# A change to a kernel

A Trainium2 kernel in Tile. Each change is traced through the code before it is run; then its result is given, and at the end why.

## The inputs

From the reference program:

~~~python
D_MODEL = 2048
BATCH = 1
SEQ = 256
DEPTH = 2
BRANCH_WIDTH = D_MODEL // 2
N_BRANCHES = 3
RET_HEADS = 4
RET_WIDTH = BRANCH_WIDTH
RET_HEAD_DIM = RET_WIDTH // RET_HEADS
RET_CHUNK = 128
RET_ROPE_BASE = 10000.0
POOL_WINDOWS = (2, 4, 8, 16)
POOL_GROUPS = len(POOL_WINDOWS)
POOL_WIDTH = BRANCH_WIDTH
POOL_GROUP_DIM = POOL_WIDTH // POOL_GROUPS
ATT_HEAD_DIM = 128
ATT_WIDTH = BRANCH_WIDTH
ATT_Q_HEADS = ATT_WIDTH // ATT_HEAD_DIM
ATT_KV_HEADS = ATT_Q_HEADS // 4
ATT_KV_WIDTH = ATT_KV_HEADS * ATT_HEAD_DIM
ATT_WINDOW = 128
ATT_BLOCK = 128
ROPE_THETA = 500000.0
ROPE_DIMS = ATT_HEAD_DIM // 4
RMS_EPS = 1e-6
NEG_BIG = -1e30
IN_SIZES = (RET_WIDTH, RET_WIDTH, RET_WIDTH, RET_WIDTH,
            POOL_WIDTH, POOL_WIDTH,
            ATT_WIDTH, ATT_KV_WIDTH, ATT_KV_WIDTH, ATT_WIDTH,
            N_BRANCHES * D_MODEL)
IN_WIDTH = sum(IN_SIZES)
kernel_name = "hybrid_retention_pool_swa_encoder"
_drawn_inputs = setup_inputs
def setup_inputs(seed: int = 0) -> dict:
    key = jax.random.key(seed)
    ks = jax.random.split(key, 14)
    f32 = jnp.float32
    D = D_MODEL
    nrm = jax.random.normal
    base = np.log(-np.log1p(-(2.0 ** (-5.0 - np.arange(RET_HEADS))))).astype(np.float32)
    base = jnp.asarray(base)[None, :]
    return {
        "x": nrm(ks[0], (BATCH, SEQ, D), f32),
        "norm_g": 1.0 + 0.02 * nrm(ks[1], (DEPTH, D), f32),
        "w_in": nrm(ks[2], (DEPTH, D, IN_WIDTH), f32) * (D ** -0.5),
        "ret_decay_fwd": base + 0.1 * nrm(ks[3], (DEPTH, RET_HEADS), f32),
        "ret_decay_bwd": base + 0.1 * nrm(ks[4], (DEPTH, RET_HEADS), f32),
        "pool_w": nrm(ks[5], (DEPTH, POOL_GROUPS, POOL_GROUP_DIM, POOL_GROUP_DIM), f32) * (POOL_GROUP_DIM ** -0.5),
        "pool_scale": 1.0 + 0.02 * nrm(ks[6], (DEPTH, POOL_WIDTH), f32),
        "attn_q_gain": 1.0 + 0.02 * nrm(ks[7], (DEPTH, ATT_HEAD_DIM), f32),
        "attn_k_gain": 1.0 + 0.02 * nrm(ks[8], (DEPTH, ATT_HEAD_DIM), f32),
        "attn_sink": 0.5 * nrm(ks[9], (DEPTH, ATT_Q_HEADS), f32),
        "w_ret": nrm(ks[10], (DEPTH, RET_WIDTH, D), f32) * (RET_WIDTH ** -0.5),
        "w_pool": nrm(ks[11], (DEPTH, POOL_WIDTH, D), f32) * (POOL_WIDTH ** -0.5),
        "w_att": nrm(ks[12], (DEPTH, ATT_WIDTH, D), f32) * (ATT_WIDTH ** -0.5),
        "w_out": nrm(ks[13], (DEPTH, D, D), f32) * (D ** -0.5),
    }
def setup_inputs(seed=0):
    import zlib
    import numpy as np
    out = dict(_drawn_inputs(seed))
    spreads = {}
    factors = {'pool_scale': 7.294, 'attn_q_gain': 8.0, 'attn_k_gain': 8.0, 'attn_sink': 8.0}
    for name, (base, spread) in spreads.items():
        noise = np.random.default_rng([zlib.crc32(name.encode()), seed]).standard_normal(out[name].shape)
        drawn = base * np.exp(spread * noise) if base else spread * noise
        out[name] = __import__('jax').numpy.asarray(drawn.astype(out[name].dtype))
    for name, factor in factors.items():
        out[name] = (out[name] * factor).astype(out[name].dtype)
    return out
~~~

## The kernel

This version passes the check below. Parts that the changes do not touch are left out, as marked.

~~~python
import math
from contextlib import ExitStack
import concourse.bass as bass
import concourse.tile as tile
from concourse import mybir
from concourse._compat import with_exitstack
from concourse.masks import make_identity
F32 = mybir.dt.float32
F32R = mybir.dt.float32r
AF = mybir.ActivationFunctionType
ALU = mybir.AluOpType
AX = mybir.AxisListType
PSUM = bass.MemoryType.PSUM
P = 128
S = 256
D = 2048
KD = D // P
DEPTH = 2
W = 1024
KW = W // P
RH = 4
RD = 256
AH = 8
AD = 128
EPS = 1e-6
NEG = -1e30
OFF = {"rq": 0, "rk": 1024, "rv": 2048, "rg": 3072, "pv": 4096, "pg": 5120, "aq": 6144, "akv": 7168, "ag": 7680, "mg": 8704}
POOL_W = (2, 4, 8, 16)
PAD = 8
N_SLOTS = 25
N_RAW, N_HI, N_LO = 4, 4, 3
N_WAKE = 9
def _plan():
    def n_tiles(name, l, c0, nk):
        return [(name, l, k2 * 256, c0, 2, 512) for k2 in range(nk // 2)]
    def t_tiles(l, c0):
        return [("w_in", l, k4 * 512, c0, 4, 256) for k4 in range(KD // 4)]
    plan = []
    for l in range(DEPTH):
        plan += n_tiles("w_in", l, OFF["akv"], KD)
        for j in range(2):
            plan += n_tiles("w_in", l, OFF["aq"] + j * 512, KD)
        for j in range(4):
            plan += t_tiles(l, OFF["ag"] + j * 256)
        for h in range(RH):
            plan += t_tiles(l, OFF["rq"] + h * RD) + t_tiles(l, OFF["rk"] + h * RD)
        for part in ("rv", "rg"):
            for j in range(2):
                plan += n_tiles("w_in", l, OFF[part] + j * 512, KD)
        for g in range(4):
            plan += t_tiles(l, OFF["pv"] + g * 256)
        for g in range(4):
            plan += t_tiles(l, OFF["pg"] + g * 256)
            if g == 2:
                plan.append(("pool_w", l, 0, 0, 4, 256))
        for b, name in ((2, "w_att"), (0, "w_ret"), (1, "w_pool")):
            for c in range(4):
                plan += n_tiles("w_in", l, OFF["mg"] + b * D + c * 512, KD)
                if b == 2 and c == 0:
                    plan.append(("pool_w", l, 512, 0, 4, 256))
                plan += n_tiles(name, l, c * 512, KW)
        for c in range(4):
            plan += n_tiles("w_out", l, c * 512, KD)
    return plan
class Side:
    def __init__(self):
        self.live = []
    def start(self, gen):
        task = Task(gen)
        self.live.append(task)
        return task
    def tick(self):
        for task in list(self.live):
            task.step()
            if task.done:
                self.live.remove(task)
class Task:
    def __init__(self, gen):
        self.gen, self.wait, self.value, self.done = gen, 0, None, False
    def step(self):
        self.wait -= 1
        if self.wait > 0:
            return
        try:
            self.wait = next(self.gen)
        except StopIteration as end:
            self.value, self.done = end.value, True
# ... lines 88 to 90 left out
def kernel_body(
# ... lines 92 to 101 left out
    attn_sink: bass.AP,
    c_rope: bass.AP,
    c_arope: bass.AP,
    c_mask: bass.AP,
# ... lines 106 to 108 left out
):
    nc = tc.nc
    cp = ctx.enter_context(tc.tile_pool(name="cp", bufs=1))
    wp = ctx.enter_context(tc.tile_pool(name="wp", bufs=1))
    sp = ctx.enter_context(tc.tile_pool(name="sp", bufs=1))
    ps_a = ctx.enter_context(tc.tile_pool(name="ps_a", bufs=2, space=PSUM))
    ps_m = ctx.enter_context(tc.tile_pool(name="ps_m", bufs=4, space=PSUM))
    uid = [0]
    def nm(s):
        uid[0] += 1
        return f"{s}_{uid[0]}"
    def slot(shape, dt, s):
        return sp.tile(shape, dt, tag="S", name=nm(s), bufs=N_SLOTS)
    def half(shape, s):
        return sp.tile(shape, F32, tag="S2", name=nm(s), bufs=7)
    def held(shape, s):
        return sp.tile(shape, F32, tag="G", name=nm(s), bufs=8)
    def tiny(shape, s):
        return sp.tile(shape, F32, tag="T", name=nm(s), bufs=24)
    def per_layer(shape, s):
        return cp.tile(shape, F32, tag=s, name=nm(s), bufs=1)
    def acc(s):
        return ps_a.tile([P, 2, 512], F32, tag="acc", name=nm(s))
    def mix(s):
        return ps_m.tile([P, 512], F32, tag="mix", name=nm(s))
    side = Side()
    start, tick = side.start, side.tick
    def need(task):
        if not isinstance(task, Task):
            return task
        if isinstance(task, First) and not task.done:
            task.step()
        while not task.done:
            tick()
        return task.value
    def until(task):
        while not task.done:
            yield 1
        return task.value
    plan = _plan()
    raws, his, los = [], [], []
    used = [0]
    def load_to(n):
        while len(raws) < min(n, len(plan)):
            i = len(raws)
            kk, w = plan[i][4:]
            raw = wp.tile([P, kk, w], F32, tag="raw", name=nm("raw"), bufs=N_RAW)
            if i == 0:
                for k in range(kk):
                    nc.sync.dma_start(out=raw[:, k], in_=weight_tiles[i][:, k * w:(k + 1) * w])
            else:
                nc.sync.dma_start(out=raw.rearrange("p k e -> p (k e)"), in_=weight_tiles[i])
            raws.append(raw)
    def hi_to(n):
        while len(his) < min(n, len(plan)):
            i = len(his)
            hi = wp.tile(list(raws[i].shape), F32R, tag="whi", name=nm("whi"), bufs=N_HI)
            if i == 0:
                for k in range(hi.shape[1]):
                    nc.vector.tensor_copy(hi[:, k], raws[i][:, k])
            else:
                nc.scalar.copy(hi, raws[i])
            his.append(hi)
    def lo_to(n):
        while len(los) < min(n, len(plan)):
            i = len(los)
            lo = wp.tile(list(raws[i].shape), F32R, tag="wlo", name=nm("wlo"), bufs=N_LO)
            if i == 0:
                for k in range(lo.shape[1]):
                    nc.vector.tensor_sub(lo[:, k], raws[i][:, k], his[i][:, k].bitcast(F32))
            else:
                nc.vector.tensor_sub(lo, raws[i], his[i].bitcast(F32))
            los.append(lo)
    def weights():
        i = used[0]
        used[0] += 1
        ahead = min(i, 1) if i < 6 else N_LO - 1
        hi_to(i + ahead + 1)
        lo_to(i + ahead + 1)
        load_to(len(los) + N_RAW)
        hi_to(i + ahead + (1 if ahead < N_LO - 1 else 2))
        return his[i], los[i]
    xa = cp.tile([P, 2, D], F32, name="xa")
    xr = x.rearrange("b (t p) d -> p (b t) d", p=P)
    def load_x(c0, n):
        nc.sync.dma_start(out=xa[:, :, c0:c0 + n], in_=xr[:, :, c0:c0 + n])
    ones = cp.tile([P, P], F32, name="ones")
    nc.vector.memset(ones, 1.0)
    cols = cp.tile([P, 48], F32, name="cols")
    xts = []
    def load_xt(n):
        while len(xts) < n:
            k2 = len(xts)
            xt = slot([P, 2, S], F32, "xt")
            (nc.scalar if 0 < k2 < 4 else nc.sync).dma_start(out=xt, in_=x_t[:, 2 * k2:2 * k2 + 2])
            xts.append(xt)
    nc.scalar.dma_start(out=cols, in_=columns)
    load_xt(1)
# ... lines 207 to 211 left out
    ident = cp.tile([P, P], F32, name="ident")
    make_identity(nc, ident)
    nhalf = cp.tile([P, 16], F32, name="nhalf")
    nc.vector.memset(nhalf, -0.5)
    def g_col(l, k):
        return cols[:, l * KD + k:l * KD + k + 1]
    def ps_col(l, k):
        return cols[:, 32 + l * KW + k:32 + l * KW + k + 1]
    rope = cp.tile([P, 2, S], F32, name="rope")
    arope = cp.tile([P, 2, 2, 32], F32, name="arope")
    mask = cp.tile([P, 2, S], F32, name="mask")
    inv = cp.tile([P, 4, S], F32, name="inv")
    gains = cp.tile([P, 2, DEPTH, AD], F32, name="gains")
    sink = cp.tile([P, DEPTH * AH], F32, name="sink")
    nsink = cp.tile([P, DEPTH * AH], F32, name="nsink")
    dec = cp.tile([P, 2, DEPTH * RH], F32, name="dec")
    lgd = cp.tile([P, 2, DEPTH * RH], F32, name="lgd")
    def rest_task():
        yield 3
        for c in range(4):
            load_x(c * 512, 512)
            yield 1
        nc.sync.dma_start(out=gains[:, 0], in_=attn_q_gain.partition_broadcast(P))
        nc.sync.dma_start(out=gains[:, 1], in_=attn_k_gain.partition_broadcast(P))
        yield 1
        nc.sync.dma_start(out=rope, in_=c_rope)
        yield 1
        nc.sync.dma_start(out=arope, in_=c_arope)
        nc.sync.dma_start(out=mask, in_=c_mask)
        nc.sync.dma_start(out=sink, in_=attn_sink.rearrange("l h -> (l h)").partition_broadcast(P))
        yield 2
        nc.sync.dma_start(out=dec[:, 0], in_=ret_decay_fwd.rearrange("l h -> (l h)").partition_broadcast(P))
        nc.sync.dma_start(out=dec[:, 1], in_=ret_decay_bwd.rearrange("l h -> (l h)").partition_broadcast(P))
        nc.sync.dma_start(out=inv, in_=c_inv.partition_broadcast(P))
        yield 8
        nc.vector.tensor_scalar(nsink, sink, -1.0, None, ALU.mult)
    def split(dst_hi, dst_lo, src, scale=None):
        if scale is None:
            nc.scalar.copy(dst_hi, src)
            nc.vector.tensor_sub(dst_lo, src, dst_hi.bitcast(F32))
        else:
            nc.scalar.activation(dst_hi, src, AF.Copy, scale=scale)
            nc.vector.scalar_tensor_tensor(dst_lo, src, scale, dst_hi.bitcast(F32), ALU.mult, ALU.subtract)
    def gemm_n(act, nk, early=False):
        pt = [mix("pn0"), mix("pn1")] if early else acc("pn")
        n2 = nk // 2
        kept = []
        def products(k2, a2, hi, lo, t):
            ts = slice(t * P, (t + 1) * P)
            order = [(kk, ai, w) for kk in range(2) for ai, w in ((0, hi), (0, lo), (1, hi))]
            if k2 == 0:
                order.sort(key=lambda o: o[2] is lo)
            for n, (kk, ai, w) in enumerate(order):
                nc.tensor.matmul(pt[t] if early else pt[:, t, :], lhsT=a2[:, kk, ai, ts], rhs=w[:, kk], start=k2 == 0 and n == 0, stop=k2 == n2 - 1 and n == 5)
        def first_products(a2, hi, lo):
            for ai, w in ((0, hi), (1, hi), (0, lo)):
                for kk in range(2):
                    for t in range(2):
                        nc.tensor.matmul(pt[:, t, :], lhsT=a2[:, kk, ai, t * P:(t + 1) * P], rhs=w[:, kk], start=ai == 0 and w is hi and kk == 0, stop=False)
        for k2 in range(n2):
            if used[0] == 0:
                hi_to(1)
                a2 = need(act[0])
                hi, lo = weights()
                need(act[1])
                first_products(a2, hi, lo)
                tick()
                continue
            a2 = need(act[k2])
            hi, lo = weights()
            if k2 + 1 < n2 and isinstance(act[k2 + 1], First):
                need(act[k2 + 1])
            products(k2, a2, hi, lo, 0)
            if early and k2 >= n2 - 2:
                kept.append((k2, a2, hi, lo, 1))
            else:
                products(k2, a2, hi, lo, 1)
            if k2 + 1 < n2:
                tick()
        for args in kept:
            products(*args)
        return pt
    def gemm_t(act):
        pt = acc("pt")
        for k4 in range(KD // 4):
            hi, lo = weights()
            for kk in range(4):
                k = k4 * 4 + kk
                a = need(act[k // 2])[:, k % 2]
                for e in range(2):
                    es = slice(e * P, (e + 1) * P)
                    def big(start, stop):
                        nc.tensor.matmul(pt[:, e, :], lhsT=hi[:, kk, es], rhs=a.rearrange("p h n -> p (h n)"), start=start, stop=stop)
                    def small():
                        nc.tensor.matmul(pt[:, e, 0:S], lhsT=lo[:, kk, es], rhs=a[:, 0, :], start=False, stop=False)
                    if k == 0:
                        big(True, False)
# ... lines 309 to 315 left out
    def summed(pt):
        b = half([P, 2, S], "tb")
        nc.scalar.copy(b, pt[:, :, S:2 * S])
        yield 1
        s = half([P, 2, S], "ts")
        nc.vector.tensor_add(s, pt[:, :, 0:S], b)
        return s, b
    def transposed(blocks, s):
        pt = mix(s)
        for i, b in enumerate(blocks):
            nc.tensor.transpose(pt[:, i * P:(i + 1) * P], b, ident)
        return pt
    def mm3(ps, a, b, first, last):
        nc.tensor.matmul(ps, lhsT=a[0], rhs=b[0], start=first, stop=False)
        nc.tensor.matmul(ps, lhsT=a[0], rhs=b[1], start=False, stop=False)
        nc.tensor.matmul(ps, lhsT=a[1], rhs=b[0], start=False, stop=last)
    def split_t(pt, s):
        o = slot([P, 2, 2, S], F32R, s)
        split(o[:, :, 0, :], o[:, :, 1, :], pt.rearrange("p (i n) -> p i n", i=2))
        return o
    def rsqrt(dst, src, n):
        nc.gpsimd.tensor_tensor(out=dst, in0=src, in1=nhalf[:, 0:n], op=ALU.pow)
    def ht_turn(k2):
        return transposed([xa[:, t, (k2 * 2 + i) * P:(k2 * 2 + i + 1) * P] for i in range(2) for t in range(2)], "pht")
    def ht_split(l, k2, pt):
        ht = slot([P, 2, 2, S], F32R, "ht")
        for i in range(2):
            nc.scalar.activation(ht[:, i, 0, :], pt[:, i * S:(i + 1) * S], AF.Copy, scale=g_col(l, k2 * 2 + i))
        for i in range(2):
            nc.vector.scalar_tensor_tensor(ht[:, i, 1, :], pt[:, i * S:(i + 1) * S], g_col(l, k2 * 2 + i), ht[:, i, 0, :].bitcast(F32), ALU.mult, ALU.subtract)
        return ht
    def stats(ss, c, ts=(0, 1)):
        for t in ts:
            junk = half([P, 512], "junk")
            nc.scalar.activation(junk, xa[:, t, c * 512:(c + 1) * 512], AF.Square, accum_out=ss[:, t, c:c + 1])
    def first_ht(k2):
        return ht_split(0, k2, xts[k2].rearrange("p k n -> p (k n)"))
        yield
    def scales_task(ss):
        yield 1
        st = tiny([P, 2], "st")
        nc.vector.reduce_sum(st, ss, axis=AX.X)
        ms = tiny([P, 2], "ms")
        nc.vector.tensor_scalar(ms, st, 1.0 / D, EPS, ALU.mult, ALU.add)
        rstd = per_layer([P, 2], "rstd")
        rsqrt(rstd, ms, 2)
        yield 1
        rs2 = per_layer([P, 2], "rs2")
        nc.vector.tensor_tensor(rs2, rstd, rstd, ALU.mult)
        nc.vector.tensor_scalar(rs2, rs2, 1.0 / AD, None, ALU.mult)
        dgs = []
        for t in range(2):
            dg = half([P, P], "dg")
            nc.vector.tensor_scalar(dg, ident, rstd[:, t:t + 1], None, ALU.mult)
            dgs.append(dg)
        tok.update(rstd=rstd, rs2=rs2)
        yield 1
        prb = mix("prb")
        for t in range(2):
            nc.tensor.matmul(prb[:, t * P:(t + 1) * P], lhsT=ones, rhs=dgs[t], start=True, stop=True)
        yield 1
        rbc = per_layer([P, S], "rbc")
        nc.vector.tensor_copy(rbc, prb[:, 0:S])
        rrope = per_layer([P, 2, S], "rrope")
        nc.vector.tensor_tensor(rrope, rope, rbc[:, None, :].to_broadcast([P, 2, S]), ALU.mult)
        tok.update(rbc=rbc, rrope=rrope)
    tok = {}
    def first_scales(ss):
        yield 5
        for c in range(4):
            stats(ss, c)
            if c < 3:
                yield 1
        return (yield from scales_task(ss))
    def wake():
        junk = tiny([P, 2], "junk0")
        nc.scalar.activation(junk, ones[:, 0:2], AF.Copy, scale=ones[:, 0:1])
        pw = mix("pw")
        for i in range(N_WAKE):
            nc.tensor.matmul(pw[:, 0:P], lhsT=ones, rhs=ones, start=True, stop=True)
    ht = [First(first_ht(k2)) for k2 in range(KD // 2)]
# ... lines 397 to 399 left out
    for l in range(DEPTH):
        def sc(t):
            return tok["rstd"][:, t:t + 1]
        def gate_task(pt):
            s, sg = yield from summed(pt)
            nc.vector.tensor_tensor(s, s, tok["rbc"][:, None, :].to_broadcast([P, 2, S]), ALU.mult)
            nc.scalar.activation(sg, s, AF.Sigmoid)
            yield 1
            o = held([P, 2, S], "silu")
            nc.vector.tensor_tensor(o, s, sg, ALU.mult)
            return o
        def qk_task(pt, nh, which):
            sq = slot([P, 2, nh, AD], F32, "sq")
            src = pt[:, :, 0:nh * AD]
# ... lines 414 to 445 left out
        def kv_task(pt):
            while "rs2" not in tok:
                yield 1
            av = slot([P, 2, 2, 2 * AD], F32R, "av")
            for t in range(2):
                split(av[:, t, 0, :], av[:, t, 1, :], pt[:, t, 2 * AD:4 * AD], sc(t))
            return av
# ... lines 453 to 459 left out
        aq = []
# ... lines 461 to 489 left out
        scale = AD ** -0.5
        def attend_task(h, ut):
            yield 1 + 5 * h
            yield from until(agt[3])
# ... lines 494 to 533 left out
        def rot_task(pt):
            s, b = yield from summed(pt)
            ta = half([P, 2, S], "ta")
            nc.vector.tensor_tensor(ta, s, tok["rrope"][:, 0:1, :].to_broadcast([P, 2, S]), ALU.mult)
            nc.vector.tensor_tensor(b, s, tok["rrope"][:, 1:2, :].to_broadcast([P, 2, S]), ALU.mult)
            yield 1
            nc.vector.tensor_tensor(ta[:, 0], ta[:, 0], b[:, 1], ALU.subtract)
            nc.vector.tensor_tensor(ta[:, 1], ta[:, 1], b[:, 0], ALU.add)
            o = slot([P, 2, 2, S], F32R, "rot")
            split(o[:, :, 0, :], o[:, :, 1, :], ta)
            return o
# ... lines 545 to 560 left out
        ut_att = []
        attention = [start(attend_task(h, ut_att)) for h in range(AH)]
        scts = []
        for h in range(RH):
# ... lines 565 to 568 left out
            scts.append(start(scores_task(h, qt, kt)))
        def rv_task(pt, outs):
            yield 1
            for t in range(2):
                v = slot([P, 2, 512], F32R, "rv")
                split(v[:, 0], v[:, 1], pt[:, t], sc(t))
                outs.append(v)
# ... lines 576 to 579 left out
        for task in attention:
            need(task)
        def rg_task(pt):
            sgs = []
            for t in range(2):
                sg = half([P, 512], "sgr")
                nc.scalar.activation(sg, pt[:, t], AF.Sigmoid, scale=sc(t))
                sgs.append(sg)
            yield 1
            g = slot([P, 2, 512], F32, "rg")
            for t in range(2):
                nc.vector.scalar_tensor_tensor(g[:, t], pt[:, t], sc(t), sgs[t], ALU.mult, ALU.mult)
            return g
        def retain_task(h, rg_t):
            yield 1 + 2 * (h % 2)
            yield from until(rv_t)
            sct = yield from until(scts[h])
            rg = yield from until(rg_t)
            pro = mix("pro")
            hs = slice((h % 2) * RD, (h % 2 + 1) * RD)
            for nt in range(2):
                ns = slice(nt * P, (nt + 1) * P)
                for mt in range(2):
                    v = rv[(h // 2) * 2 + mt]
                    mm3(pro[:, nt * S:(nt + 1) * S], (sct[:, mt, 0, ns], sct[:, mt, 1, ns]), (v[:, 0, hs], v[:, 1, hs]), mt == 0, mt == 1)
            yield 1
            s2 = tiny([P, 2], "s2")
            for nt in range(2):
                junk = half([P, S], "junk2")
                nc.scalar.activation(junk, pro[:, nt * S:(nt + 1) * S], AF.Square, accum_out=s2[:, nt:nt + 1])
            yield 1
            m2 = tiny([P, 2], "m2")
            nc.vector.tensor_scalar(m2, s2, 1.0 / RD, EPS * RD, ALU.mult, ALU.add)
            rr = tiny([P, 2], "rr")
            rsqrt(rr, m2, 2)
            yield 1
            u = half([P, 2, S], "ur")
            for nt in range(2):
                nc.vector.scalar_tensor_tensor(u[:, nt], pro[:, nt * S:(nt + 1) * S], rr[:, nt:nt + 1], rg[:, nt, hs], ALU.mult, ALU.mult)
            yield 1
            pu = transposed([u[:, nt, i * P:(i + 1) * P] for i in range(2) for nt in range(2)], "pu")
            yield 1
            return split_t(pu, "utr")
        ut_ret = []
        for j in range(2):
            rg_t = start(rg_task(gemm_n(ht, KD)))
            tick()
            ut_ret += [start(retain_task(2 * j + i, rg_t)) for i in range(2)]
        def pooled_task(g, pt):
            s, _ = yield from summed(pt)
            yield 1
            L = S + 2 * PAD
            u = slot([P, 2, L], F32, "up")
            nc.vector.memset(u[:, :, 0:PAD], 0.0)
            nc.vector.memset(u[:, :, PAD + S:L], 0.0)
            nc.vector.tensor_tensor(u[:, :, PAD:PAD + S], s, tok["rbc"][:, None, :].to_broadcast([P, 2, S]), ALU.mult)
            cur = u
            a, b = 0, L
            d = 0
            for i in range(g + 1):
                nx = slot([P, 2, L], F32, "win")
                if i == 0:
                    a += 1
                    nc.vector.tensor_tensor(nx[:, :, a:b], cur[:, :, a:b], cur[:, :, a - 1:b - 1], ALU.add)
                    d = 1
                else:
                    a += d
                    b -= d
                    nc.vector.tensor_tensor(nx[:, :, a:b], cur[:, :, a - d:b - d], cur[:, :, a + d:b + d], ALU.add)
                    d *= 2
                cur = nx
                if i % 2 == 0:
                    yield 1
            m = half([P, 2, S], "pm")
            nc.vector.tensor_tensor(m, cur[:, :, PAD:PAD + S], inv[:, g:g + 1, :].to_broadcast([P, 2, S]), ALU.mult)
            nc.vector.tensor_tensor(m, m, u[:, :, PAD:PAD + S], ALU.subtract)
            o = slot([P, 2, 2, S], F32R, "pt")
            nc.scalar.copy(o[:, :, 0, :], m)
            yield 1
            nc.vector.tensor_sub(o[:, :, 1, :], m, o[:, :, 0, :].bitcast(F32))
            return o
        def pool_out_task(g, py):
            yield 1
            y = half([P, 2, S], "y")
            for e in range(2):
                nc.vector.scalar_tensor_tensor(y[:, e], py[:, e * S:(e + 1) * S], ps_col(l, 2 * g + e), pgt[g].value[:, e], ALU.mult, ALU.mult)
            ut = slot([P, 2, 2, S], F32R, "utp")
            nc.scalar.copy(ut[:, :, 0, :], y)
            yield 1
            nc.vector.tensor_sub(ut[:, :, 1, :], y, ut[:, :, 0, :].bitcast(F32))
            return ut
        def pool_out(g2):
            hi, lo = weights()
            tasks = []
            for gi in range(2):
                g = 2 * g2 + gi
                p = need(pools[g])
                py = mix("py")
                for e in range(2):
                    es = slice(e * P, (e + 1) * P)
                    for dt in range(2):
                        r = gi * 2 + dt
                        mm3(py[:, e * S:(e + 1) * S], (hi[:, r, es], lo[:, r, es]), (p[:, dt, 0, :], p[:, dt, 1, :]), dt == 0, dt == 1)
                need(pgt[g])
                tasks.append(start(pool_out_task(g, py)))
            tick()
            return tasks
        pools, pgt, ut_pool = [], [], []
        for g in range(4):
            pools.append(start(pooled_task(g, gemm_t(ht))))
            tick()
        for g in range(4):
            pgt.append(start(gate_task(gemm_t(ht))))
            tick()
            if g == 2:
                ut_pool += pool_out(0)
        def merge_task(b, c, pt, gs):
            yield 1
            if b == 0:
                m = slot([P, 2, 512], F32, "mrg")
                merged.append(m)
                for t in range(2):
                    nc.vector.tensor_tensor(m[:, t], pt[:, t], gs[t], ALU.mult)
                return
            m = merged[c]
            for t in range(2):
                nc.vector.tensor_tensor(gs[t], pt[:, t], gs[t], ALU.mult)
                nc.vector.tensor_tensor(m[:, t], m[:, t], gs[t], ALU.add)
        def turn_task(c, j, merge_t):
            yield from until(merge_t)
            m = merged[c]
            yield 1 + j
            pm = transposed([m[:, t, (2 * j + i) * P:(2 * j + i + 1) * P] for i in range(2) for t in range(2)], "pmt")
            yield 1
            return split_t(pm, "mt")
        merged = []
        mt_tiles = []
        for b, ut in enumerate((ut_att, ut_ret, ut_pool)):
            for c in range(4):
                pt = gemm_n(ht, KD)
                gs = []
                for t in range(2):
                    g = half([P, 512], "mg")
                    nc.scalar.activation(g, pt[:, t], AF.Sigmoid, scale=sc(t))
                    gs.append(g)
                tick()
                if b == 0 and c == 0:
                    ut_pool += pool_out(1)
                merge_t = start(merge_task(b, c, gemm_n(ut, KW), gs))
                tick()
                if b == 2:
                    mt_tiles += [start(turn_task(c, j, merge_t)) for j in range(2)]
        last = l + 1 == DEPTH
        if not last:
            ss = per_layer([P, 2, 4], "ss")
        orr = out.rearrange("b (t p) d -> p (b t) d", p=P)
        def residual_task(c, pt):
            cs = slice(c * 512, (c + 1) * 512)
            yield 1
            for t in range(2):
                nc.vector.tensor_tensor(xa[:, t, cs], pt[:, t], xa[:, t, cs], ALU.add)
            stats(ss, c)
            return
        def next_ht(nl, k2, residual_t):
            yield from until(residual_t)
            yield 1 + k2 % 2
            pt = ht_turn(k2)
            yield 1
            return ht_split(nl, k2, pt)
        def next_scales(residual_t):
            yield from until(residual_t)
            tok.clear()
            return (yield from scales_task(ss))
        ht_next = []
        for c in range(4):
# ... lines 755 to 761 left out
            else:
                o = slot([P, 2, 512], F32, "o")
                cs = slice(c * 512, (c + 1) * 512)
                if c < 3:
                    for t in range(2):
                        nc.vector.tensor_tensor(o[:, t], pt[:, t], xa[:, t, cs], ALU.add)
                        nc.sync.dma_start(out=orr[:, t, cs], in_=o[:, t])
                    tick()
                    continue
                nc.vector.tensor_tensor(o[:, 0], pt[0], xa[:, 0, cs], ALU.add)
                nc.sync.dma_start(out=orr[:, 0, cs], in_=o[:, 0])
                for i, queue in enumerate((nc.scalar, nc.sync)):
                    js = slice(c * 512 + i * 256, c * 512 + (i + 1) * 256)
                    nc.vector.tensor_tensor(o[:, 1, i * 256:(i + 1) * 256], pt[1][:, i * 256:(i + 1) * 256], xa[:, 1, js], ALU.add)
                    queue.dma_start(out=orr[:, 1, js], in_=o[:, 1, i * 256:(i + 1) * 256])
                tick()
        ht = ht_next
def _laid_out(inputs):
    import numpy as np
    a = {name: np.asarray(v) for name, v in inputs.items()}
    x = a["x"]
    plan = _plan()
    tiles = np.empty((len(plan), P, 1024), np.float32)
    for i, (name, l, r0, c0, kk, w) in enumerate(plan):
        mat = a[name][l]
        if name == "pool_w":
            mat = mat.reshape(W, 256)
        tiles[i] = mat[r0:r0 + kk * P, c0:c0 + w].reshape(kk, P, w).transpose(1, 0, 2).reshape(P, kk * w)
    rows = np.concatenate([a["norm_g"].reshape(DEPTH * KD, P), a["pool_scale"].reshape(DEPTH * KW, P)])
    return {"x": x, "x_t": x[0].T.reshape(KD, P, S).transpose(1, 0, 2), "columns": rows.T, "weight_tiles": tiles,
            **{name: a[name] for name in ("ret_decay_fwd", "ret_decay_bwd", "attn_q_gain", "attn_k_gain", "attn_sink")}}
_OUTS = [((1, S, D), "float32")]
def _constants():
    import numpy as np
    f = np.float32
    n = np.arange(S, dtype=f)
    inv = (f(1.0) / (f(10000.0) ** np.linspace(0.0, 1.0, RD // 2, dtype=f))).astype(f)
    ang = (inv[:, None] * n[None, :]).astype(f).astype(np.float64)
    rope = np.stack([np.cos(ang), np.sin(ang)], axis=1).astype(f)
    ainv = (f(500000.0) ** (-np.arange(16, dtype=f) / f(16))).astype(f)
    aang = (n[:, None] * ainv[None, :]).astype(f).astype(np.float64)
    ar = np.stack([np.concatenate([t, t], axis=1) for t in (np.cos(aang), np.sin(aang))]).astype(f)
    arope = ar.reshape(2, 2, P, 32).transpose(2, 0, 1, 3)
    i = np.arange(S)
    diff = i[None, :] - i[:, None]
# ... lines 807 to 813 left out
def kernel(**inputs):
# ... lines 815 to 823 left out
    for name, a in given.items():
        a = _np.ascontiguousarray(a)
        arrays[f"in_{name}_dram"] = a
        args.append(nc.dram_tensor(f"in_{name}_dram", a.shape, _mybir.dt.from_np(a.dtype), kind="ExternalInput").ap())
    for i, (shape, dtype) in enumerate(_OUTS):
        dt = _mybir.dt.from_np(_np.dtype(dtype))
        args.append(nc.dram_tensor(f"out_{i}_dram", shape, dt, kind="ExternalOutput").ap())
# ... lines 831 to 836 left out
~~~

## The check

Each version is built for the chip and then run in the instruction-level simulator with its race detector on. The run must end, and the outputs must be finite and agree with the reference within bounds. A version can fail by a data race, a semaphore race, a deadlock, NaN or inf, wrong values, a read of memory that it has not written, or a refusal by the build. The simulator fills memory that was never written with NaN and refuses most reads of bytes that still belong to an earlier tile. Tile gives a tile its slot at its first write; tiles of one tag take their slots in the order in which the code first writes them, while other ready work may be reordered; a deadlock over slots is found when the kernel is built. The race detector takes semaphore waits and drains, with what follows from them, as order. Queue order serves between TensorE's matmuls and transposes, except in the row-tile case below; on another engine it does not order a compute instruction's write after an earlier compute instruction's read, whatever the distance. It also counts as data races, when nothing orders them, two engines on one PSUM bank and 32-partition quadrant, reads included; two matmuls from different row tiles of one tiling mode into one bank and quadrant; and two Pool instructions in which different Q7 cores both read or both write the same 16 partitions, the cores being counted from each operand's start partition. A wait on an engine's compute instruction covers its earlier compute instructions. Most reads of SBUF or PSUM bytes last written under another tensor's name are refused, padding included.

## Change 1, to the kernel above

~~~diff
--- before.py
+++ after.py
@@ -27,41 +27,74 @@
 OFF = {"rq": 0, "rk": 1024, "rv": 2048, "rg": 3072, "pv": 4096, "pg": 5120, "aq": 6144, "akv": 7168, "ag": 7680, "mg": 8704}
 POOL_W = (2, 4, 8, 16)
 PAD = 8
-N_SLOTS = 25
+N_SLOTS = 26
 N_RAW, N_HI, N_LO = 4, 4, 3
 N_WAKE = 9
+COMBOS_AT = 8
+MERGE_STD = (("mg", 2), ("mg", 3), ("mg", 0), ("w", 0), ("mg", 1), ("w", 1))
+BRANCHES = ((2, "w_att"), (0, "w_ret"), (1, "w_pool"))
+AFTER = {12: "P1", 14: "P2", 17: "Q5", 23: "P6", 26: "Q3", 29: "P7", 34: "Q4"}
 def _plan():
+    tiles, uses = [], []
+    def tile_no(name, l, rows, c0, w):
+        tiles.append((name, l, rows, c0, w))
+        return len(tiles) - 1
     def n_tiles(name, l, c0, nk):
-        return [(name, l, k2 * 256, c0, 2, 512) for k2 in range(nk // 2)]
+        return [(name, l, [k2 * 256, k2 * 256 + P], c0, 512) for k2 in range(nk // 2)]
     def t_tiles(l, c0):
-        return [("w_in", l, k4 * 512, c0, 4, 256) for k4 in range(KD // 4)]
-    plan = []
+        return [("w_in", l, [(k4 * 4 + i) * P for i in range(4)], c0, 256) for k4 in range(KD // 4)]
+    def use(ts):
+        uses.extend(("tile", tile_no(*t)) for t in ts)
+    def pool_tiles(l, g2):
+        use([("pool_w", l, [g2 * 512 + i * P for i in range(4)], 0, 256)])
+    def merge(l, b, name, late_pool):
+        quarter = {}
+        for i in range(2):
+            for j in range(2):
+                for q in range(2):
+                    quarter[i, j, q] = tile_no(name, l, [(4 * q + 2 * kk + i) * P for kk in range(2)], 1024 + 512 * j, 512)
+        n = 0
+        for what, c in MERGE_STD:
+            ts = n_tiles("w_in", l, OFF["mg"] + b * D + c * 512, KD) if what == "mg" else n_tiles(name, l, c * 512, KW)
+            for t in ts:
+                use([t])
+                n += 1
+                for q in range(2) if n in AFTER else ():
+                    stage = {"P1": 0, "Q5": 1, "P6": 2, "Q4": 3}
+                    prod = AFTER[n]
+                    if prod in stage:
+                        st = stage[prod]
+                        uses.append(("chain", (l, b, q), st, quarter[((0, 0), (0, 1), (1, 1), (1, 0))[st] + (q,)],
+                                     None if st == 3 else quarter[((0, 1), (1, 1), (1, 0))[st] + (q,)]))
+                    elif prod == "P7":
+                        uses.append(("sum", quarter[0, 1, q], quarter[1, 1, q]))
+                    else:
+                        uses.append(("tile", quarter[1, 0 if prod == "P2" else 1, q]))
+            if what == "mg" and c == 2 and late_pool:
+                pool_tiles(l, 1)
     for l in range(DEPTH):
-        plan += n_tiles("w_in", l, OFF["akv"], KD)
+        use(n_tiles("w_in", l, OFF["akv"], KD))
         for j in range(2):
-            plan += n_tiles("w_in", l, OFF["aq"] + j * 512, KD)
+            use(n_tiles("w_in", l, OFF["aq"] + j * 512, KD))
         for j in range(4):
-            plan += t_tiles(l, OFF["ag"] + j * 256)
+            use(t_tiles(l, OFF["ag"] + j * 256))
         for h in range(RH):
-            plan += t_tiles(l, OFF["rq"] + h * RD) + t_tiles(l, OFF["rk"] + h * RD)
+            use(t_tiles(l, OFF["rq"] + h * RD) + t_tiles(l, OFF["rk"] + h * RD))
         for part in ("rv", "rg"):
             for j in range(2):
-                plan += n_tiles("w_in", l, OFF[part] + j * 512, KD)
+                use(n_tiles("w_in", l, OFF[part] + j * 512, KD))
+        merge(l, *BRANCHES[0], False)
         for g in range(4):
-            plan += t_tiles(l, OFF["pv"] + g * 256)
+            use(t_tiles(l, OFF["pv"] + g * 256))
         for g in range(4):
-            plan += t_tiles(l, OFF["pg"] + g * 256)
+            use(t_tiles(l, OFF["pg"] + g * 256))
             if g == 2:
-                plan.append(("pool_w", l, 0, 0, 4, 256))
-        for b, name in ((2, "w_att"), (0, "w_ret"), (1, "w_pool")):
-            for c in range(4):
-                plan += n_tiles("w_in", l, OFF["mg"] + b * D + c * 512, KD)
-                if b == 2 and c == 0:
-                    plan.append(("pool_w", l, 512, 0, 4, 256))
-                plan += n_tiles(name, l, c * 512, KW)
+                pool_tiles(l, 0)
+        merge(l, *BRANCHES[1], True)
+        merge(l, *BRANCHES[2], False)
         for c in range(4):
-            plan += n_tiles("w_out", l, c * 512, KD)
-    return plan
+            use(n_tiles("w_out", l, c * 512, KD))
+    return tiles, uses
 class Side:
     def __init__(self):
         self.live = []
@@ -112,7 +145,7 @@
     wp = ctx.enter_context(tc.tile_pool(name="wp", bufs=1))
     sp = ctx.enter_context(tc.tile_pool(name="sp", bufs=1))
     ps_a = ctx.enter_context(tc.tile_pool(name="ps_a", bufs=2, space=PSUM))
-    ps_m = ctx.enter_context(tc.tile_pool(name="ps_m", bufs=4, space=PSUM))
+    ps_m = ctx.enter_context(tc.tile_pool(name="ps_m", bufs=1, space=PSUM))
     uid = [0]
     def nm(s):
         uid[0] += 1
@@ -129,8 +162,12 @@
         return cp.tile(shape, F32, tag=s, name=nm(s), bufs=1)
     def acc(s):
         return ps_a.tile([P, 2, 512], F32, tag="acc", name=nm(s))
+    ring = ["m0", "m1", "m2", "m3"]
+    def bank(tag, s):
+        return ps_m.tile([P, 512], F32, tag=tag, name=nm(s))
     def mix(s):
-        return ps_m.tile([P, 512], F32, tag="mix", name=nm(s))
+        ring.append(ring.pop(0))
+        return bank(ring[-1], s)
     side = Side()
     start, tick = side.start, side.tick
     def need(task):
@@ -145,22 +182,37 @@
         while not task.done:
             yield 1
         return task.value
-    plan = _plan()
+    tiles, uses = _plan()
     raws, his, los = [], [], []
     used = [0]
+    chains = {}
+    def tile_of(n):
+        _, _, rows, _, w = tiles[n]
+        return [P, len(rows), w], weight_tiles[n].rearrange("p (k e) -> p k e", k=len(rows))
     def load_to(n):
-        while len(raws) < min(n, len(plan)):
+        while len(raws) < min(n, len(uses)):
             i = len(raws)
-            kk, w = plan[i][4:]
-            raw = wp.tile([P, kk, w], F32, tag="raw", name=nm("raw"), bufs=N_RAW)
+            kind = uses[i][0]
+            if kind == "chain":
+                _, key, stage, no, _ = uses[i]
+                if stage == 0:
+                    shape, src = tile_of(no)
+                    chains[key] = slot(shape, F32, "chain")
+                    nc.sync.dma_start(out=chains[key], in_=src)
+                raws.append(chains[key])
+                continue
+            shape, src = tile_of(uses[i][1])
+            raw = wp.tile(shape, F32, tag="raw", name=nm("raw"), bufs=N_RAW)
             if i == 0:
-                for k in range(kk):
-                    nc.sync.dma_start(out=raw[:, k], in_=weight_tiles[i][:, k * w:(k + 1) * w])
+                for k in range(shape[1]):
+                    nc.sync.dma_start(out=raw[:, k], in_=src[:, k])
             else:
-                nc.sync.dma_start(out=raw.rearrange("p k e -> p (k e)"), in_=weight_tiles[i])
+                nc.sync.dma_start(out=raw, in_=src)
+            if kind == "sum":
+                nc.gpsimd.dma_start(out=raw, in_=tile_of(uses[i][2])[1], accum_op=ALU.add)
             raws.append(raw)
     def hi_to(n):
-        while len(his) < min(n, len(plan)):
+        while len(his) < min(n, len(uses)):
             i = len(his)
             hi = wp.tile(list(raws[i].shape), F32R, tag="whi", name=nm("whi"), bufs=N_HI)
             if i == 0:
@@ -170,7 +222,7 @@
                 nc.scalar.copy(hi, raws[i])
             his.append(hi)
     def lo_to(n):
-        while len(los) < min(n, len(plan)):
+        while len(los) < min(n, len(uses)):
             i = len(los)
             lo = wp.tile(list(raws[i].shape), F32R, tag="wlo", name=nm("wlo"), bufs=N_LO)
             if i == 0:
@@ -178,6 +230,8 @@
                     nc.vector.tensor_sub(lo[:, k], raws[i][:, k], his[i][:, k].bitcast(F32))
             else:
                 nc.vector.tensor_sub(lo, raws[i], his[i].bitcast(F32))
+            if uses[i][0] == "chain" and uses[i][4] is not None:
+                nc.gpsimd.dma_start(out=raws[i], in_=tile_of(uses[i][4])[1], accum_op=ALU.add)
             los.append(lo)
     def weights():
         i = used[0]
@@ -217,7 +271,6 @@
         return cols[:, l * KD + k:l * KD + k + 1]
     def ps_col(l, k):
         return cols[:, 32 + l * KW + k:32 + l * KW + k + 1]
-    rope = cp.tile([P, 2, S], F32, name="rope")
     arope = cp.tile([P, 2, 2, 32], F32, name="arope")
     mask = cp.tile([P, 2, S], F32, name="mask")
     inv = cp.tile([P, 4, S], F32, name="inv")
@@ -233,8 +286,6 @@
             yield 1
         nc.sync.dma_start(out=gains[:, 0], in_=attn_q_gain.partition_broadcast(P))
         nc.sync.dma_start(out=gains[:, 1], in_=attn_k_gain.partition_broadcast(P))
-        yield 1
-        nc.sync.dma_start(out=rope, in_=c_rope)
         yield 1
         nc.sync.dma_start(out=arope, in_=c_arope)
         nc.sync.dma_start(out=mask, in_=c_mask)
@@ -252,7 +303,7 @@
         else:
             nc.scalar.activation(dst_hi, src, AF.Copy, scale=scale)
             nc.vector.scalar_tensor_tensor(dst_lo, src, scale, dst_hi.bitcast(F32), ALU.mult, ALU.subtract)
-    def gemm_n(act, nk, early=False):
+    def gemm_n(act, nk, early=False, between=None):
         pt = [mix("pn0"), mix("pn1")] if early else acc("pn")
         n2 = nk // 2
         kept = []
@@ -286,6 +337,8 @@
                 kept.append((k2, a2, hi, lo, 1))
             else:
                 products(k2, a2, hi, lo, 1)
+            if between:
+                between()
             if k2 + 1 < n2:
                 tick()
         for args in kept:
@@ -369,6 +422,8 @@
             nc.vector.tensor_scalar(dg, ident, rstd[:, t:t + 1], None, ALU.mult)
             dgs.append(dg)
         tok.update(rstd=rstd, rs2=rs2)
+        rope = half([P, 2, S], "rope")
+        nc.sync.dma_start(out=rope, in_=c_rope)
         yield 1
         prb = mix("prb")
         for t in range(2):
@@ -625,6 +680,132 @@
             rg_t = start(rg_task(gemm_n(ht, KD)))
             tick()
             ut_ret += [start(retain_task(2 * j + i, rg_t)) for i in range(2)]
+        def add_merged(first, m, part, gate):
+            if first:
+                nc.vector.tensor_tensor(m, part, gate, ALU.mult)
+            else:
+                nc.vector.tensor_tensor(gate, part, gate, ALU.mult)
+                nc.vector.tensor_tensor(m, m, gate, ALU.add)
+        def merge_task(first, c, pt, gs):
+            yield 1
+            for t in range(2):
+                add_merged(first, merged[c][:, t], pt[:, t], gs[t])
+        def corner_task(first, c, t, gates, op, a, b):
+            yield 1
+            while c not in gates:
+                yield 1
+            g = gates[c][t]
+            if op is not None:
+                part = half([P, 512], "part")
+                nc.vector.tensor_tensor(part, a, b, op)
+            else:
+                part = a
+            add_merged(first, merged[c][:, t], part, g)
+        def combos_task(j, ut, outs):
+            yield 1 + 2 * j
+            u = ut[j]
+            u = (yield from until(u)) if isinstance(u, Task) else u
+            s = half([P, 2, S], "us")
+            nc.vector.tensor_tensor(s, u[:, :, 0, :].bitcast(F32), u[:, :, 1, :].bitcast(F32), ALU.add)
+            c = half([P, 4, P], "uc")
+            a11, a21, a12, a22 = s[:, 0, 0:P], s[:, 0, P:S], s[:, 1, 0:P], s[:, 1, P:S]
+            nc.vector.tensor_tensor(c[:, 0], a21, a22, ALU.subtract)
+            nc.vector.tensor_tensor(c[:, 1], c[:, 0], a11, ALU.subtract)
+            nc.vector.tensor_tensor(c[:, 2], a11, a21, ALU.subtract)
+            nc.vector.tensor_tensor(c[:, 3], a12, c[:, 1], ALU.add)
+            o = slot([P, 4, 2, P], F32R, "uo")
+            split(o[:, :, 0, :], o[:, :, 1, :], c)
+            return o
+        def turn_task(c, j, done):
+            for task in done:
+                yield from until(task)
+            m = merged[c]
+            yield 1 + j
+            pm = transposed([m[:, t, (2 * j + i) * P:(2 * j + i + 1) * P] for i in range(2) for t in range(2)], "pmt")
+            yield 1
+            return split_t(pm, "mt")
+        def merge_branch(which, ut, late_pool=None):
+            first, last = which == 0, which == 2
+            gates, combos, snaps, done = {}, [], {}, {}
+            state = {"n": 0}
+            ring[:] = ["m2", "m3"]
+            def snap(name, src):
+                snaps[name] = held([P, 512], name)
+                nc.scalar.copy(snaps[name], src)
+            def corner(c, t, op, a, b):
+                if c not in merged:
+                    merged[c] = slot([P, 2, 512], F32, "mrg")
+                done[c, t] = start(corner_task(first, c, t, gates, op, a, b))
+            def product(name):
+                if name == "P1":
+                    state["x"] = bank("m0", "px")
+                if name in ("P2", "Q5"):
+                    state["v"] = bank("m1", "pv")
+                acc_ = state["x"] if name in ("P1", "P6", "P7", "Q4") else state["v"]
+                fresh = name in ("P1", "P2", "Q5")
+                for q in range(2):
+                    hi, lo = weights()
+                    for kk in range(2):
+                        j = 2 * q + kk
+                        if name in ("P1", "P2", "Q4"):
+                            i, t = {"P1": (0, 0), "P2": (1, 0), "Q4": (1, 1)}[name]
+                            u = need(ut[j])
+                            a = [u[:, i, h, t * P:(t + 1) * P] for h in range(2)]
+                        else:
+                            u = need(combos[j])
+                            a = [u[:, ("Q5", "P6", "P7", "Q3").index(name), h] for h in range(2)]
+                        for n, (ah, w) in enumerate(((a[0], hi), (a[0], lo), (a[1], hi))):
+                            nc.tensor.matmul(acc_, lhsT=ah, rhs=w[:, kk], start=fresh and q == 0 and kk == 0 and n == 0,
+                                             stop=q == 1 and kk == 1 and n == 2, skip_group_check=not fresh)
+                if name == "P1":
+                    snap("p1", acc_)
+                elif name == "P2":
+                    corner(2, 0, ALU.add, acc_, snaps["p1"])
+                elif name == "Q5":
+                    snap("q5", acc_)
+                elif name == "P6":
+                    snap("u2", acc_)
+                elif name == "Q3":
+                    corner(3, 0, ALU.subtract, acc_, snaps["u2"])
+                elif name == "P7":
+                    snap("u3", acc_)
+                    corner(3, 1, ALU.subtract, snaps["q5"], snaps["u3"])
+                else:
+                    corner(2, 1, None, acc_, None)
+            def between():
+                state["n"] += 1
+                if state["n"] == COMBOS_AT:
+                    combos.extend(start(combos_task(j, ut, combos)) for j in range(4))
+                if state["n"] in AFTER:
+                    product(AFTER[state["n"]])
+            for what, c in MERGE_STD:
+                if what == "mg":
+                    pt = gemm_n(ht, KD, between=between)
+                    gates[c] = []
+                    for t in range(2):
+                        g = held([P, 512], "mg") if c >= 2 else half([P, 512], "mg")
+                        nc.scalar.activation(g, pt[:, t], AF.Sigmoid, scale=sc(t))
+                        gates[c].append(g)
+                    tick()
+                    if c == 2 and late_pool:
+                        late_pool()
+                else:
+                    if c not in merged:
+                        merged[c] = slot([P, 2, 512], F32, "mrg")
+                    pt = gemm_n(ut, KW, between=between)
+                    done[c, 0] = done[c, 1] = start(merge_task(first, c, pt, gates[c]))
+                    tick()
+                    if last:
+                        for j in range(2):
+                            mt_of[c, j] = start(turn_task(c, j, [done[c, 0]]))
+            if last:
+                for c in (2, 3):
+                    for j in range(2):
+                        mt_of[c, j] = start(turn_task(c, j, [done[c, 0], done[c, 1]]))
+            ring[:] = ["m0", "m1", "m2", "m3"] if not last else ring
+            return
+        merged, mt_of = {}, {}
+        merge_branch(0, ut_att)
         def pooled_task(g, pt):
             s, _ = yield from summed(pt)
             yield 1
@@ -693,42 +874,12 @@
             tick()
             if g == 2:
                 ut_pool += pool_out(0)
-        def merge_task(b, c, pt, gs):
-            yield 1
-            if b == 0:
-                m = slot([P, 2, 512], F32, "mrg")
-                merged.append(m)
-                for t in range(2):
-                    nc.vector.tensor_tensor(m[:, t], pt[:, t], gs[t], ALU.mult)
-                return
-            m = merged[c]
-            for t in range(2):
-                nc.vector.tensor_tensor(gs[t], pt[:, t], gs[t], ALU.mult)
-                nc.vector.tensor_tensor(m[:, t], m[:, t], gs[t], ALU.add)
-        def turn_task(c, j, merge_t):
-            yield from until(merge_t)
-            m = merged[c]
-            yield 1 + j
-            pm = transposed([m[:, t, (2 * j + i) * P:(2 * j + i + 1) * P] for i in range(2) for t in range(2)], "pmt")
-            yield 1
-            return split_t(pm, "mt")
-        merged = []
-        mt_tiles = []
-        for b, ut in enumerate((ut_att, ut_ret, ut_pool)):
-            for c in range(4):
-                pt = gemm_n(ht, KD)
-                gs = []
-                for t in range(2):
-                    g = half([P, 512], "mg")
-                    nc.scalar.activation(g, pt[:, t], AF.Sigmoid, scale=sc(t))
-                    gs.append(g)
-                tick()
-                if b == 0 and c == 0:
-                    ut_pool += pool_out(1)
-                merge_t = start(merge_task(b, c, gemm_n(ut, KW), gs))
-                tick()
-                if b == 2:
-                    mt_tiles += [start(turn_task(c, j, merge_t)) for j in range(2)]
+        def late_pool():
+            ut_pool.extend(pool_out(1))
+        merge_branch(1, ut_ret, late_pool)
+        merge_branch(2, ut_pool)
+        ring[:] = ["m0", "m1", "m2", "m3"]
+        mt_tiles = [mt_of[c, j] for c in range(4) for j in range(2)]
         last = l + 1 == DEPTH
         if not last:
             ss = per_layer([P, 2, 4], "ss")
@@ -780,13 +931,14 @@
     import numpy as np
     a = {name: np.asarray(v) for name, v in inputs.items()}
     x = a["x"]
-    plan = _plan()
+    plan, _ = _plan()
     tiles = np.empty((len(plan), P, 1024), np.float32)
-    for i, (name, l, r0, c0, kk, w) in enumerate(plan):
+    for i, (name, l, rows, c0, w) in enumerate(plan):
         mat = a[name][l]
         if name == "pool_w":
             mat = mat.reshape(W, 256)
-        tiles[i] = mat[r0:r0 + kk * P, c0:c0 + w].reshape(kk, P, w).transpose(1, 0, 2).reshape(P, kk * w)
+        for k, r0 in enumerate(rows):
+            tiles[i][:, k * w:(k + 1) * w] = mat[r0:r0 + P, c0:c0 + w]
     rows = np.concatenate([a["norm_g"].reshape(DEPTH * KD, P), a["pool_scale"].reshape(DEPTH * KW, P)])
     return {"x": x, "x_t": x[0].T.reshape(KD, P, S).transpose(1, 0, 2), "columns": rows.T, "weight_tiles": tiles,
             **{name: a[name] for name in ("ret_decay_fwd", "ret_decay_bwd", "attn_q_gain", "attn_k_gain", "attn_sink")}}
~~~

### Trace

1. The hunks in order.
- `N_SLOTS` goes 25→26, and the schedule constants are new.
- `_plan` returns `tiles` and `uses`.
- `ps_m` becomes four one-buffer tags, m0..m3, taken in rotation.
- `load_to`/`lo_to` gain chain and sum weights with accumulating GpSimd DMAs.
- The constant `rope` becomes a tag-S2 half in `scales_task`.
- `gemm_n` gains `between`.
- A seven-product merge replaces columns 1024..2047 of each branch, and branch 0 moves ahead of pooling.
- `_laid_out` packs per row list.

2. Is the algebra right? Quarter `(i,j,q)` takes rows `(4*q+2*kk+i)*P`, which is block 2·(2q+kk)+i. That matches `u[:, i, h, ...]` with j=2q+kk. Let d=a21−a22.
- Q5=d(B11+B12), P6=(d−a11)(B11+B12+B22), P7=(a11−a21)(B12+B22), Q3=(a12+d−a11)B22, Q4=a22·(all four).
- Corner (2,0): P1+P2 = a11B11+a12B21.
- Corner (3,0): Q5+Q3−(P1+P6) = a11B12+a12B22.
- Corner (3,1): Q5−(P1+P6+P7) = a21B12+a22B22.
- Corner (2,1): P1+P6+P7 = a21B11−a22(B11+B12+B22); adding Q4 gives a21B11+a22B21.

All four are correct.

3. Does the weight order agree? The plan's `n` and `state["n"]` both advance after one standard tile: mg2 1–8, mg3 9–16, mg0 17–24, w0 25–28, mg1 29–36, w1 37–40. At 12 both take P1 for q=0,1, and at 34 both take Q4. The late pool tile follows n=8 on both sides, only in branch 1. Tile 0 is still the first akv tile, and 16 weight tiles per branch remain.

4. Can a chain be read at the wrong stage? Stage 0 loads B11; after `nc.vector.tensor_sub(lo, ...)` the next quarter is added, in the order B12, B22, B21. The hi copy of stage 1 must be issued after that add. P1 and Q5 of one q lie eight uses apart, and `hi_to` runs at most one use beyond `lo_to`, so it is. The accumulate's read and write of the chain follow the ACT and DVE reads by tile dependencies. The Trainium skill puts accumulating DMAs on GpSimd only and requires an earlier access of the same bytes to finish first; `nc.gpsimd.dma_start(..., accum_op=ALU.add)` is on that queue, and Tile places the wait. In the sum case the sync load and the add hit the same `raw`, the same dependency.

5. PSUM: `ps_a` holds 2×2 banks and `ps_m` 4, eight in all. Does `start=False` after a read accumulate? Bank m0 is written by P1 with start, then P6, P7, Q4; no other tile takes m0 meanwhile because `ring[:] = ["m2", "m3"]`. As the Trainium skill states, the bits stay set until the next clearing matmul in that bank, and the hardware allows a synchronised mid-group read. Q5 opens a new m1 tile at 17, while corner (2,0) read the P2 tile at the tick after 15. The snapshots are ACT copies ordered against later matmuls. Each corner's DVE operation has at most one PSUM input.

6. Two ring banks in branch 0: retains 2 and 3 are still live. By ticks, pro2 goes to m2 at 2, pro3 to m3 at 4, pu2 to m2 at 6 after pro2's last read at 5, and pu3 to m3 at 8 after the read at 7. In branch 1 two `py` tiles fit. At the end of branch 2 three turns write at one tick on the restored four-bank ring, and their splits precede the reuse of those banks. Attention and scores, partly left out, also rotate; their bodies are not guessed at.

7. S slots, the likeliest deadlock.
- Branch 0 near n=29: ht 8, ut_att 4, utr 4, chains 2, combos 4, merged 3 = 25.
- Pooling starts with ht 8, utr 4, merged 4 = 16. The merged tiles stand where the attention outputs stood.
- Branch 1 peak: ht 8, utr 4, merged 4, chains 2, utp 4, combos 4 = 26. Pools 2 and 3 had their last read in `pool_out(1)` at n=8, before those utp and combos tiles are written.
- Branch 2: 22, plus two mt tiles from c=0.

The peak equals 26, so each first write finds a slot.

8. G has 8 buffers. Branch 1 at n=8 has two silus and two gates; at 17 there is one c2 gate, two c3 gates and q5. S2 has 7: rope with two dg is three; the two y, us and uc make four; the c=0 gates with a part make three. `uc` is 4·128·4 = 2048 bytes and fits the half.

9. Rope: `half([P, 2, S], "rope")` is written by DMA before the `rrope` product reads it, two yields later, in each layer. The printed lines name no other reader.

10. SBUF bytes per partition.
- Constants: xa 16384, ones 512, cols 192, ident 512, nhalf 64, arope 512, mask 2048, inv 4096, gains 2048, four small ones 256 = 26624.
- Per layer: rbc 1024, rrope 2048, three padded to 32 = 3168.
- Weights 11·4096=45056; S 106496; S2 14336; G 16384.
- T, with 32 bytes a slot: 768.

The sum is 212832 against about 208 KiB, so almost nothing remains. The widest T tile lies in unprinted lines; with nh=4 a [P,2,4] tile is 32 bytes. Dropping the 2048-byte rope is what makes the extra slot fit, but the total cannot be closed fully.

11. Is any gate or merged tile read unwritten? `gates[c]` is filled without a tick between creation and fill, and corners wait on `while c not in gates`. Each half of `merged[c]` is multiplied into by branch 0 before any later add. Turns for c=2,3 wait on both corners.

12. Weighing: no fault is found. The riskiest new access is the accumulate into a chain tile, closed by its position after the lo subtraction and the eight-use spacing. The remaining risks are the very tight SBUF sum and the unprinted bank rotation. The forecast is a pass.

Verdict before the run: it passes the check (chance of passing: 74 in 100).

### Result

The version passed the check. It also gave the right result on a Trainium2 chip.

## Why change 1 passed

A near version deadlocked:

~~~text
DeadlockException: Deadlock detected!
Tile uo_1040_5386 (needed by I-5387, InstTensorCopy from kernel.py::304) is waiting for a slot of tag 'S' of pool 'sp' (bufs=25); all of that tag's slots are held by chain_984_5126, chain_989_5148, ht_18_135, ht_21_145, ht_28_174, ht_32_197, ht_36_220, ht_40_244, ht_44_268, ht_54_304, mrg_678_3496, mrg_731_3752, mrg_745_3816, mrg_792_4057, uo_1009_5242, uo_1026_5319, uo_995_5185, utp_1001_5210, utp_1003_5215, utp_946_4914, utp_948_4919, utr_582_3053, utr_594_3105, utr_628_3271, utr_640_3323.
[cut]
~~~

From that version to this one:

~~~diff
--- before.py
+++ after.py
@@ -28,5 +28,5 @@
 POOL_W = (2, 4, 8, 16)
 PAD = 8
-N_SLOTS = 25
+N_SLOTS = 26
 N_RAW, N_HI, N_LO = 4, 4, 3
 N_WAKE = 9
@@ -272,5 +272,4 @@
     def ps_col(l, k):
         return cols[:, 32 + l * KW + k:32 + l * KW + k + 1]
-    rope = cp.tile([P, 2, S], F32, name="rope")
     arope = cp.tile([P, 2, 2, 32], F32, name="arope")
     mask = cp.tile([P, 2, S], F32, name="mask")
@@ -288,6 +287,4 @@
         nc.sync.dma_start(out=gains[:, 0], in_=attn_q_gain.partition_broadcast(P))
         nc.sync.dma_start(out=gains[:, 1], in_=attn_k_gain.partition_broadcast(P))
-        yield 1
-        nc.sync.dma_start(out=rope, in_=c_rope)
         yield 1
         nc.sync.dma_start(out=arope, in_=c_arope)
@@ -426,4 +423,6 @@
             dgs.append(dg)
         tok.update(rstd=rstd, rs2=rs2)
+        rope = half([P, 2, S], "rope")
+        nc.sync.dma_start(out=rope, in_=c_rope)
         yield 1
         prb = mix("prb")
~~~

The likeliest break was the S tag in branch 1, while the seven products are set up. Live together there are eight `ht`, four `utr`, four `mrg`, two `chain`, four `utp` and four `uo`: 26 tiles. `N_SLOTS = 26` gives each one a slot.

The near version had 25. Its message lists exactly 2 chain, 8 ht, 4 mrg, 3 uo, 4 utp and 4 utr, which is 25, and `uo_1040_5386`, the fourth combos tile, waits. None of the holders can end first. `utr` feeds the remaining `w_ret` products, `utp` feeds branch 2, and `mrg` the later sums. `ht` feeds the gates, and `chain` and `uo` serve products still ahead in the code. The rule comes from the message and from the stated slot behaviour: a slot is taken at the first write, in code order.

One more slot costs 4096 bytes per partition. The printed tiles with the constant `rope` and 25 slots come to 210784; adding a slot alone would give 214880, above the Trainium skill's figure of about 208 KiB. Removing `rope = cp.tile(...)` and its load, and using `rope = half([P, 2, S], "rope")` from the existing S2 tag, frees 2048 and gives 212832. That the 26-slot version without the rope move would be refused is not run.

The trace in hindsight. Step 7 decided it: its branch 1 peak of 26 is the near version's 25 holders plus the waiting `uo`. Step 10's 212832 recounts, and the pass settles its unprinted T tiles.

Step 4 is false: "P1 and Q5 of one q lie eight uses apart". They are nine apart: the other q, tiles 13 and 14, two P2 uses, and tiles 15, 16 and 17 lie between. Eight holds from Q5 to P6, so its conclusion stands.

Step 7 is false in "before those utp and combos tiles are written": two of the four `utp` come from `pool_out(0)`, before `pool_out(1)`. The count is unchanged.

Step 6 left the rotation of the attention and scores banks open, because those lines are left out; the pass settles it.

To carry over. When a change adds tiles to a shared tag and moves stages, list by name every tile live at the worst first write, compare the count with `bufs`, then add up in bytes what one more slot costs.
